# A change to a kernel

A Trainium2 kernel in raw Bass for eight cores. Each change is traced through the code before it is run; then its result is given, and at the end why.

## The inputs

From the reference program:

~~~python
D_MODEL = 1024
BATCH = 8
SEQ = 2048
DEPTH = 1
DEC_BATCH = 128
DEC_SEQ = 1
PAST_LEN = 16384
PAGE_SIZE = 128
POOL_WINDOWS = (2, 4, 8, 16)
N_POOL_GROUPS = len(POOL_WINDOWS)
POOL_WIDTH = D_MODEL // 2
POOL_GROUP = POOL_WIDTH // N_POOL_GROUPS
POOL_STATE = max(POOL_WINDOWS) - 1
GMLP_WIDTH = D_MODEL // 2
N_GMLP_GROUPS = 4
GMLP_GROUP = GMLP_WIDTH // N_GMLP_GROUPS
CHUNK = 128
D_FF = -(-8 * D_MODEL // (3 * 256)) * 256
IN_WIDTH = POOL_WIDTH + 2 * GMLP_WIDTH + 2 * D_MODEL
EPS = 1e-6
kernel_name = "pool_gmlp_gated_hybrid_step"
def setup_inputs(seed: int = 0) -> dict:
    key = jax.random.key(seed)
    ks = jax.random.split(key, 20)
    f32 = jnp.float32
    def nrm(k, shape, scale):
        return jax.random.normal(k, shape, f32) * scale
    def gain(k, shape):
        return 1.0 + 0.02 * jax.random.normal(k, shape, f32)
    return {
        "x_prompt": nrm(ks[0], (BATCH, SEQ, D_MODEL), 1.0),
        "x_sample": nrm(ks[1], (DEC_BATCH, DEC_SEQ, D_MODEL), 1.0),
        "state_pool": nrm(ks[2], (DEPTH, DEC_BATCH, POOL_STATE, POOL_WIDTH), 1.0),
        "w_in": nrm(ks[3], (DEPTH, D_MODEL, IN_WIDTH), D_MODEL ** -0.5),
        "g_mix": gain(ks[4], (DEPTH, D_MODEL)),
        "w_pool": nrm(ks[5], (DEPTH, N_POOL_GROUPS, POOL_GROUP, POOL_GROUP), POOL_GROUP ** -0.5),
        "s_pool": gain(ks[6], (DEPTH, POOL_WIDTH)),
        "w_s": nrm(ks[7], (DEPTH, N_GMLP_GROUPS, CHUNK, CHUNK), CHUNK ** -0.5),
        "b_s": gain(ks[8], (DEPTH, N_GMLP_GROUPS, CHUNK)),
        "g_v": gain(ks[9], (DEPTH, GMLP_WIDTH)),
        "w_pool_out": nrm(ks[10], (DEPTH, POOL_WIDTH, D_MODEL), POOL_WIDTH ** -0.5),
        "w_gmlp_out": nrm(ks[11], (DEPTH, GMLP_WIDTH, D_MODEL), GMLP_WIDTH ** -0.5),
        "w_out": nrm(ks[12], (DEPTH, D_MODEL, D_MODEL), D_MODEL ** -0.5),
        "g_ffn": gain(ks[13], (DEPTH, D_MODEL)),
        "w_gate": nrm(ks[14], (DEPTH, D_MODEL, D_FF), D_MODEL ** -0.5),
        "w_up": nrm(ks[15], (DEPTH, D_MODEL, D_FF), D_MODEL ** -0.5),
        "w_down": nrm(ks[16], (DEPTH, D_FF, D_MODEL), D_FF ** -0.5),
        "g_final": gain(ks[17], (D_MODEL,)),
    }
~~~

## The kernel

This version passes the check below. Parts that the changes do not touch are left out, as marked.

~~~python
import numpy as np
from contextlib import ExitStack
import concourse.bass as bass
import concourse.mybir as mybir
from concourse.bass_utils import run_bass_kernel_spmd
F32 = mybir.dt.float32
F16 = mybir.dt.float16
AF = mybir.ActivationFunctionType
ALU = mybir.AluOpType
D = 1024
DFF = 2816
NF = DFF // 128
SEQ = 2048
NSMP = 16
NCORES = 8
NT = SEQ // 128
TOK = SEQ + NSMP
EPS = 1e-6
XW = 1032
NBANK = 8
ENGS = ('sp', 'pool', 'act', 'dve', 'pe')
NFA = 10
HTOK = TOK // 2
NJ = 3
WJ = HTOK // NJ
NXS = 6
GRAN = 16
LAG = 3000.0
HSL = 1000.0
ENTER = 650.0
LAND = 750.0
C_ID = 0
C_GT = 128
C_BS = 136
C_SM = C_BS + 512
C_IC = C_SM
C_SP = C_IC + 64
C_W00 = C_SP + 4
C_B0 = C_W00 + 4
C_GVT = C_B0 + 4
C_MASK = C_GVT + 4
C_WS = C_MASK + 128
C_STB = C_WS + 512
C_WP = C_STB + 1024
C_SEL = C_WP + 512
C_GV = C_SEL + 128
C_GF = C_GV + 512
C_GN = C_GF + 1024
C_ALL = C_GN + 1024
def unit_list():
    u = []
# ... lines 52 to 55 left out
    for d in range(8):
        if d % 2 == 0:
            u.append(('go', d // 2))
        u += [('ga', d), ('gb', d)]
    u += [('wo', k) for k in range(8)]
    for f in range(NF):
        u += [('wg', f), ('wu', f), ('wd', f)]
    return u
UNITS = unit_list()
UIDX = {u: i for i, u in enumerate(UNITS)}
class PT:
    def __init__(self):
        self.bank = None
        self.ops = []
        self.lw = None
        self.rd = []
class PV:
    def __init__(self, pt, fn):
        self.pt = pt
        self.fn = fn
# ... lines 76 to 78 left out
class Rings:
    def __init__(self):
        self.t = 0.0
        self.q = [[], []]
        self.gate = [0.0, 0.0]
        self.pend = []
    def left(self, i):
        return sum(x[0] * x[1] for x in self.q[i])
    def enter(self, o):
        i = 1 if o.eng == 'pool' else 0
        if not self.q[i]:
            self.gate[i] = self.t + (LAG if self.q[1 - i] else 0.0)
        self.q[i].append([o.nbytes[0], o.nbytes[1], o])
    def add(self, t, o):
        self.pend.append((t, o.i, o))
        self.pend.sort()
    def step(self, limit):
        while True:
            while self.pend and self.pend[0][0] <= self.t:
                self.enter(self.pend.pop(0)[2])
# ... lines 99 to 136 left out
class Prog:
    def __init__(self, PS):
        self.PS = PS
        self.ops = []
        self.lw = {}
        self.rd = {}
        self.gc = {}
        self.untracked = set()
    def r(self, x):
        return x.fn(self.PS[x.pt.bank]) if isinstance(x, PV) else x
# ... lines 147 to 158 left out
        base = int(ap.offset) % dims[0][0]
# ... lines 160 to 167 left out
    def add(self, eng, fn, reads=(), writes=(), dur=100.0, lat=100.0, prio=0.0, dma=None, nbytes=0,
# ... lines 169 to 171 left out
        o.eng, o.fn, o.dur, o.lat, o.prio, o.dma, o.nbytes = eng, fn, dur, lat, prio, dma, nbytes
# ... lines 173 to 220 left out
        return o
    def schedule(self, bank_free0):
        ops = self.ops
        for o in ops:
# ... lines 225 to 239 left out
        def est(o, ready):
            t = max(free[o.eng], ready)
            if o.alloc:
                fb = [bank_free[b] for b in range(NBANK) if bank_pt[b] is None]
                if len(fb) < len(o.alloc):
                    return None
                t = max(t, sorted(fb)[len(o.alloc) - 1])
            return t
        nleft = len(ops)
        def release(o):
            for s in o.succs:
                q = ops[s]
                q.npred -= 1
                if q.npred == 0:
                    rd = 0.0
                    for p in q.preds:
                        if q.eng == 'pe' and ops[p].eng == 'pe':
                            rd = max(rd, ops[p].end)
                        else:
                            rd = max(rd, ops[p].done)
                    cand[q.eng].append((rd + q.margin, s))
# ... lines 261 to 376 left out
    def run(self, eng, e, sems):
        for o in self.order[eng]:
            for (sk, val) in o.waits:
                e.wait_ge(sems[sk], val)
            ins = o.fn(e)
            if o.dma is not None:
                ins.then_inc(sems[o.dma], 16)
            else:
                ins.then_inc(sems['E_' + eng], 1)
def nfree(ap):
    n = 1
    for (_, c) in list(ap.ap)[1:]:
        n *= int(c)
    return n
def build_nc():
    nc = bass.Bass("TRN2", target_bir_lowering=False, dynamic_dma_scratch_size=4096)
    def din(name, shape):
        return nc.dram_tensor(name, list(shape), F32, kind="ExternalInput").ap()
    def dout(name, shape):
        return nc.dram_tensor(name, list(shape), F32, kind="ExternalOutput").ap()
# ... lines 397 to 406 left out
    xd = nc.dram_tensor("xd", [SEQ, D], F32, kind="Internal").ap()
    st3 = st.rearrange("(b k) c -> b k c", k=15)
    es = ExitStack()
    with es:
        def sb(name, shape, dt):
            return es.enter_context(nc.sbuf_tensor(name, list(shape), dt))
# ... lines 413 to 417 left out
        X = sb("X", [128, NXS + 1, XW], F32)
        Fr = sb("Fr", [128, 4472], F32)
# ... lines 420 to 422 left out
        NCOL = 72
# ... lines 424 to 433 left out
        gT = idg[:, 128:136]
# ... lines 435 to 453 left out
        def mt(n):
            a = Mr[:, mo[0]:mo[0] + n]
            mo[0] += n
            return a
# ... lines 458 to 464 left out
        bs_repf = mt(256).bitcast(F16)
        bs_rep = bs_repf.rearrange("p (g i) -> p g i", g=4)
        wsb = mt(528)
        bs_row = wsb[:, 0:512]
        ones = nout[:, 384:512]
        AB = mt(1088).rearrange("p (a t) -> p a t", a=2)
# ... lines 471 to 473 left out
        mgo = M16[:, 17408:17408 + 4096].rearrange("p (g c) -> p g c", g=4)
# ... lines 475 to 478 left out
        hb = [Sx[:, 8 * HTOK + i * 1032:8 * HTOK + i * 1032 + 1024] for i in range(4)]
# ... lines 480 to 482 left out
        PS = [es.enter_context(nc.psum_tensor("ps%d" % i, [128, 512], F32)) for i in range(NBANK)]
        P = Prog(PS)
        P.untracked.add('junk')
        def mm(pt, sl, pairs, prio, start=True, stop=True, after=(), more=False):
            out = PV(pt, sl)
            n = nfree(pairs[0][1])
            rd = [x for pr in pairs for x in pr]
            def fn(e):
                ap = P.r(out)
                ins = None
                for i, (l, rr) in enumerate(pairs):
                    ins = e.matmul(out=ap, lhsT=l, rhs=rr, start=(start and i == 0),
                                   stop=(stop and i == len(pairs) - 1), skip_group_check=more)
                return ins
            f = 4.0 if pairs[0][1].dtype == F32 else 1.0
            per = max(25.0, n / 2.4 * f + 2.5)
            return P.add('pe', fn, reads=rd, writes=[out], dur=per * len(pairs), lat=140.0, prio=prio, after=after)
        def pe_multi(pt, items, prio, per, reads, nmm):
            out = PV(pt, lambda p: p[:, :])
            return P.add('pe', lambda e: items(e, PS[pt.bank]), reads=reads, writes=[out],
                         dur=per * nmm, lat=140.0, prio=prio)
        def act(out, in_, func, prio, scale=1.0, accum=None, n=None):
            reads = [in_] + ([scale] if not isinstance(scale, float) else [])
            writes = [out] + ([accum] if accum is not None else [])
            def fn(e):
                kw = {}
                if accum is not None:
                    kw['accum_out'] = accum
                return e.activation(out=P.r(out), in_=P.r(in_), func=func, scale=scale, **kw)
# ... lines 512 to 516 left out
        def vdur(n, per):
            return n * per + 65.0
        def vtt(out, a, b, op, prio, n, eng='dve', per=1.04, margin=0.0):
            return P.add(eng, lambda e: e.tensor_tensor(out=P.r(out), in0=P.r(a), in1=P.r(b), op=op),
                         reads=[a, b], writes=[out], dur=vdur(n, per), lat=145.0, prio=prio, margin=margin)
        def vhh(out, a, b, op, prio, n, margin=0.0):
            return vtt(out, a, b, op, prio, n, per=0.52, margin=margin)
        def vstt(out, a, sc, b, op0, op1, prio, n):
            rd = [a, b] + ([sc] if not isinstance(sc, float) else [])
            return P.add('dve', lambda e: e.scalar_tensor_tensor(out=P.r(out), in0=P.r(a), scalar=sc,
                                                                 in1=P.r(b), op0=op0, op1=op1),
                         reads=rd, writes=[out], dur=vdur(n, 1.04) + 65.0, lat=145.0, prio=prio)
        def vts(out, a, s1, s2, op0, op1, prio, n):
            rd = [a] + [s for s in (s1, s2) if s is not None and not isinstance(s, float)]
            return P.add('dve', lambda e: e.tensor_scalar(out=P.r(out), in0=P.r(a), scalar1=s1, scalar2=s2,
                                                          op0=op0, op1=op1),
                         reads=rd, writes=[out], dur=vdur(n, 0.6), lat=145.0, prio=prio)
        def vcopy(out, a, prio, n, eng='dve', per=0.6):
            return P.add(eng, lambda e: e.tensor_copy(out=P.r(out), in_=P.r(a)),
                         reads=[a], writes=[out], dur=vdur(n, per), lat=145.0, prio=prio)
        def memset(eng, ap, val, prio=-5.0):
            return P.add(eng, lambda e: e.memset(ap, val), writes=[ap], dur=vdur(nfree(ap), 1.04),
                         lat=145.0, prio=prio)
        def rows(n, b):
            return (max(1.0, n / 16.0), 45.0 + b * 0.04)
        def dma(q, out, in_, sem, nbytes, prio, after=(), tr=False):
            def fn(e):
                if tr:
                    return e.dma_start_transpose(out=out, in_=in_)
                return e.dma_start(out=out, in_=in_)
            return P.add(q, fn, reads=[in_], writes=[out],
                         dur=(570.0 if q == 'pool' else 450.0), lat=0.0, prio=prio, dma=sem, nbytes=nbytes,
                         after=after, margin=(300.0 if q == 'pool' else 0.0))
        where = {}
        def load(u, ap, sem, prio, after=()):
            where[u] = ap
            o_ = dma('pool', ap, wpk[UIDX[u], :, :], sem, rows(128, 4096), prio, after)
            o_.slack = HSL if prio < 0.35 else 0.0
            return o_
        def U(u):
            return where[u]
# ... lines 558 to 560 left out
        def xtile(t):
            return xt_of[t]
        x_dma = {}
        def xload(t, prio, after=()):
            s_ = xtile(t)
            if t < NT:
                o_ = dma('sp', slots[s_][:, 0:D], xp[t * 128:(t + 1) * 128, :], 'x%d' % s_, rows(128, 4096), prio, after)
            else:
                o_ = dma('sp', slots[s_][:NSMP, 0:D], xs[:, :], 'x%d' % s_, rows(16, 4096), prio, after)
            x_dma[t] = o_
        on = memset('dve', ones[0:1, :], 1.0, -9.0)
        xload(0, -10.0)
        dma('act', idg[:, :], cst[:, C_ID:C_ID + 136], 'c0', rows(128, 544), -9.9)
        dma('act', bs_row[0:1, :], cst[0:1, C_BS:C_BS + 512], 'c4', rows(1, 2048), -9.8)
        for t in range(1, NXS):
            xload(t, -10.0 + 0.1 * t)
        wd_ = {}
        for g in range(4):
            wd_[('a', g)] = load(('a', g), Sx[:, g * 1024:(g + 1) * 1024], 'w%d' % g, 0.1 + 0.01 * g)
        for k in range(4):
            wd_[('v', k)] = load(('v', k), Sx[:, 4 * HTOK + k * 1024:4 * HTOK + (k + 1) * 1024], 'w%d' % (4 + k),
                                 0.2 + 0.01 * k)
        for g in range(4):
            wd_[('u', g)] = load(('u', g), spare[:, g, :], 'w%d' % (8 + g), 0.3 + 0.01 * g)
        def cload(dst, c0, n, sem, prio, after, R=128):
            dma('sp', dst, cst[:R, c0:c0 + n], sem, rows(R, 4 * n), prio, after=[after])
        cload(cg, C_SM, 720, 'c3', -9.64, wd_[('a', 2)])
        cload(gv[:NSMP, :], C_GV, 512, 'c2', -9.61, wd_[('u', 2)], NSMP)
        cload(sgf, C_STB, 1664, 'c10', -1.2, wd_[('u', 3)])
        for g in range(4):
            wd_[('po', g)] = load(('po', g), mgo[:, g, :], 'w%d' % (12 + g), 0.4 + 0.01 * g, after=[wd_[('u', 1)]])
        zm = memset('dve', Pr[:, 0, 1408:2048], 0.0, -6.0)
        memset('dve', mhalf[:, :], -0.5)
# ... lines 594 to 597 left out
        vcopy(ident_b[:, :], ident_f, -5, 128)
        act(samT[0:1, 0:8], mhalf[0:1, 0:1].to_broadcast([1, 8]), AF.Square, -9.0, n=8)
        def spread(row, dst, n, prio, after=()):
            for c in range(0, n, 512):
                pt = PT()
                mm(pt, lambda p: p[:, :], [(ones[0:1, :], row[0:1, c:c + 512])], prio, after=after)
                vcopy(dst[:, c:c + 512], PV(pt, lambda p: p[:, :]), prio, 512, per=1.04)
        col = [0]
        def newcol():
            col[0] += 1
            return (col[0] % (NCOL // 4)) * 4
        def rstd(src, R, inv, prio):
            k = newcol()
            n = nfree(src)
            act(junk[:R, 0:n], src, AF.Square, prio, scale=inv, accum=ss[:R, k:k + 1], n=n)
            P.add('pool', lambda e: e.tensor_tensor(out=rs[:R, k:k + 1], in0=ss[:R, k:k + 1],
                                                    in1=mhalf[:R, 0:1], op=ALU.pow),
                  reads=[ss[:R, k:k + 1], mhalf[:R, :]], writes=[rs[:R, k:k + 1]],
                  dur=(560.0 if prio < 100.0 else 850.0), lat=(200.0 if prio < 100.0 else 300.0), prio=-6.0)
            return rs[:R, k:k + 1]
        hbn = [0]
        sca = lambda t: False
        def norm(t, grep, prio, xbar):
            R = 128 if t < NT else NSMP
            xt = slots[xtile(t)]
            r = rstd(xt[:R, 0:D + 1], R, 1.0 / 32.0, prio)
            hi = hbn[0] % len(hb)
            hbn[0] += 1
            if grep is None:
                if sca(t):
                    act(hb[hi][:R, :], xt[:R, 0:D], AF.Copy, prio, scale=r, n=D)
                else:
                    vts(hb[hi][:R, :], xt[:R, 0:D], r, None, ALU.mult, ALU.bypass, prio, D)
            elif grep.dtype == F16:
                act(hb[hi][:R, :], xt[:R, 0:D], AF.Copy, prio, scale=r, n=D)
                vhh(hb[hi][:R, :], hb[hi][:R, :], grep[:R, :], ALU.mult, prio, D)
            dst = hT[:, :, t * 128:t * 128 + R]
            if xbar:
                return dma('sp', dst, hb[hi][:R, :], 't%d' % hi, (64.0, 24.0) if R == 128 else (8.0, 24.0), prio, tr=True)
            pt = PT()
            def trf(e, ps):
                pb = ps[:, :].bitcast(F16).rearrange("p (k t) -> p k t", k=8)
                ins = None
                for kc in range(8):
                    ins = e.transpose(out=pb[:, kc, :R], in_=hb[hi][:R, kc * 128:(kc + 1) * 128],
                                      identity=ident_b[:R, :R])
                return ins
            pe_multi(pt, trf, prio, 57.0 if R == 128 else 25.0, [hb[hi][:R, :], ident_b[:R, :R]], 8)
            src = PV(pt, lambda p: p[:, :].bitcast(F16).rearrange("p (k t) -> p k t", k=8)[:, :, :R])
            if grep is None:
                return vtt(dst, src, gT.rearrange("p (k o) -> p k o", o=1).to_broadcast([128, 8, R]), ALU.mult, prio, 8 * R)
            return act(dst, src, AF.Copy, prio, n=8 * R)
        fv = [0]
        fu = [0]
        gelus = []
        sigs = []
        def table(func, done):
            o_ = act(tmp16[0:1, 0:8], mhalf[0:1, 0:1].to_broadcast([1, 8]), func, -8.0, n=8)
            o_.dur = 1400.0
            o_.preds = sorted(set(o_.preds) | set(q.i for q in done))
            return o_
        def follow(o_, pre):
            o_.preds = sorted(set(o_.preds) | {pre.i})
            return o_
        def a_stage(b, g, segs, prio):
            ai = g % 2
            for (c0, W) in segs:
                pt = PT()
                mm(pt, lambda p, W=W: p[:, :W],
                   [(U(('a', g))[:, k * 128:(k + 1) * 128], hT[:, k, c0:c0 + W]) for k in range(8)], prio)
                lo = 32 + c0 - b * 512
                act(AB[:, ai, lo:lo + W], PV(pt, lambda p, W=W: p[:, :W]), AF.Copy, prio)
        npp_pt = PT()
        def chain(b, g, prio):
            ai = g % 2
            w = 2 ** (g + 1)
            A = AB[:, ai, :]
            L = 512
            dst = pooled[:, g, b * L:(b + 1) * L]
            if g == 0:
                vtt(dst, A[:, 31:31 + L], A[:, 32:32 + L], ALU.subtract, prio, L)
                if b == 0:
                    P.add('dve', lambda e: e.memset(pooled[:, 0, 0:1], 0.0), writes=[pooled[:, 0, 0:1]],
                          dur=70.0, lat=145.0, prio=prio)
            else:
                n = L + w
                d0, d1 = A[:, 32 - w:32 + L], A[:, 32 - 2 * w:32 + L - w]
                W = wsb[:, 16 - w:16 + L]
                P.add('dve', lambda e: e.tensor_tensor_scan(out=W, data0=d0, data1=d1, initial=0.0,
                                                            op0=ALU.add, op1=ALU.subtract),
                      reads=[d0, d1], writes=[W], dur=vdur(n, 2.08), lat=145.0, prio=prio)
                vstt(dst, A[:, 32:32 + L], float(-w), wsb[:, 16:16 + L], ALU.mult, ALU.add, prio, L)
                if b == 0:
                    vtt(tmp16[:, :], wsb[:, 16:32], invcnt[:, g, :], ALU.mult, prio, 16)
                    vstt(pooled[:, g, 0:16], A[:, 32:48], float(-w), tmp16[:, :], ALU.mult, ALU.add, prio, 16)
            if b < 3:
                vcopy(halo[:, g, :], A[:, 16 + L:32 + L], prio, 16)
            else:
                def tr(e, ps):
                    return e.transpose(out=ps[:15, g * 128:(g + 1) * 128], in_=A[:, L + 17:L + 32],
                                       identity=ident_f)
                pe_multi(npp_pt, tr, prio, 230.0, [A[:, L + 17:L + 32], ident_f], 1)
        def chain_sample(g, prio):
            w = 2 ** (g + 1)
            pt = PT()
            mm(pt, lambda p: p[:, 0:NSMP],
               [(stb[:120, i, g * 128:(g + 1) * 128], sel[:120, i, g, :]) for i in range(2)], prio)
            vstt(pooled[:, g, SEQ:TOK], aTs[:, g, :], float(1 - w), PV(pt, lambda p: p[:, 0:NSMP]),
                 ALU.mult, ALU.add, prio, 16)
        def v_tile(t, prio):
            R = 128 if t < NT else NSMP
# ... lines 709 to 727 left out
        def u_sample(prio):
# ... lines 729 to 731 left out
            def um(e, p):
                ins = None
                for g in range(4):
                    for k in range(8):
                        ins = e.matmul(out=p[:, g * 16:(g + 1) * 16], lhsT=uw[g][:, k * 128:(k + 1) * 128], rhs=rh[k],
                                       start=(k == 0), stop=(k == 7))
                return ins
# ... lines 739 to 743 left out
            def trs(e, p):
                ins = None
                for g in range(4):
                    ins = e.transpose(out=p[:, :].bitcast(F16)[:, g * 16:(g + 1) * 16],
                                      in_=vtok[:NSMP, 8, g * 128:(g + 1) * 128], identity=ident_b[:NSMP, :NSMP])
                return ins
            pe_multi(ps, trs, prio, 60.0, [vtok[:NSMP, 8, :], ident_b[:NSMP, :NSMP]], 4)
            s4 = stmp.rearrange("p (g t) -> p g t", g=4)
            bc = lambda c: c.rearrange("p (g o) -> p g o", o=1).to_broadcast([128, 4, 16])
            vtt(s4, PV(ps, lambda p: p[:, :].bitcast(F16)[:, 0:64].rearrange("p (g t) -> p g t", g=4)), bc(w00rep),
                ALU.mult, prio, 64)
            vtt(s4, s4, bc(b0rep), ALU.add, prio, 64)
            vtt(sgT[:, :, SEQ:TOK], s4, fs.rearrange("p (g t) -> p g t", g=4), ALU.mult, prio, 64)
        def a_sample(prio):
            pt = PT()
            rh = [hT[:, k, SEQ:TOK] for k in range(8)]
            aw = [U(('a', g)) for g in range(4)]
            def am(e, p):
                ins = None
                for g in range(4):
                    for k in range(8):
                        ins = e.matmul(out=p[:, g * 16:(g + 1) * 16], lhsT=aw[g][:, k * 128:(k + 1) * 128], rhs=rh[k],
                                       start=(k == 0), stop=(k == 7))
                return ins
            pe_multi(pt, am, prio, 50.0, rh + aw, 32)
            act(aTs[:, :, :], PV(pt, lambda p: p[:, 0:64].rearrange("p (g t) -> p g t", g=4)), AF.Copy, prio, n=64)
        def u_stage(b, g, prio):
# ... lines 771 to 778 left out
            tl = [(4 * b + j) % 8 for j in range(4)]
            def spat(e, p):
                ins = None
                for j, tv in enumerate(tl):
                    ins = e.matmul(out=p[:, j * 128:(j + 1) * 128],
                                   lhsT=vtok[:, tv, g * 128:(g + 1) * 128], rhs=wsT[:, g, :],
                                   start=True, stop=True)
                return ins
            pe_multi(ps, spat, prio, 57.0, [vtok[:, tv, g * 128:(g + 1) * 128] for tv in tl] + [wsT[:, g, :]], 4)
            sv = PV(ps, lambda p: p[:, :].rearrange("p (j i) -> p j i", j=4))
            vstt(sv, sv, gvT[:, g:g + 1], bs_rep[:, g:g + 1, :].to_broadcast([128, 4, 128]), ALU.mult, ALU.add,
                 prio, 512)
            vtt(sgT[:, g, c0:c0 + W], Fb[:, fi, :W], PV(ps, lambda p: p[:, :]), ALU.mult, prio, 512)
        def xl(t):
            xload(t, -10.0 + 0.1 * t)
        for t in range(4):
            norm(t, None, -4.0 + 0.1 * t, False)
            xl(t + NXS)
        xl(NT)
        for g in range(4):
            vtt(wsT[:, g, :], ws_raw[:, g, :], mask, ALU.mult, 8.0, 128, margin=6000.0)
        spread(bs_row, bs_repf, 512, 21.0, [wd_[('a', 3)]])
        for b in range(4):
            base = 100.0 * b
            if b > 0:
                for t in range(4 * b, 4 * b + 4):
                    norm(t, None, base - 85.0 + 0.1 * (t % 4), False)
                    if t + NXS < NT:
                        xl(t + NXS)
            if b == 1:
                norm(NT, None, base + 15.0, False)
                for g in range(4):
                    vts(wpTb[:, g, :], wp_raw[:, g, :], spT[:, g:g + 1], None, ALU.mult, ALU.bypass, base + 50.0, 128)
                for g in range(4):
                    for h in range(2):
                        pt = PT()
                        mm(pt, lambda p: p[:, :], [(wpTb[:, g, :], U(('po', g))[:, h * 512:(h + 1) * 512])], base + 58.0)
                        act(Wp[:, g, h * 512:(h + 1) * 512], PV(pt, lambda p: p[:, :]), AF.Copy, base + 58.0,
                            scale=1.0 / 2 ** (g + 1))
                a_sample(base + 55.0)
            for g in range(4):
                ai = g % 2
                w = 2 ** (g + 1)
                if w < 16:
                    memset('dve', AB[:, ai, 32 - 2 * w:32 - w], 0.0, base + 9.0)
                vcopy(AB[:, ai, 32 - w:32], halo[:, g, 16 - w:16], base + 9.0, 16)
                segs = [[(0, 128), (128, 128), (256, 256)], [(512, 256), (768, 256)], [(1024, 512)], [(1536, 512)]][b]
                a_stage(b, g, segs, base + (10.0 if b < 3 else 20.0) + g)
# ... lines 827 to 829 left out
            if b == 3:
                act(nout[:15, :], PV(npp_pt, lambda p: p[:15, :]), AF.Copy, base + 40.0)
                dma('sp', npp[:, :], nout[:15, :], 'q1', rows(16, 2048), 900)
            if b == 2:
                pt = PT()
                def atr(e, p):
                    ins = None
                    for g in range(4):
                        ins = e.transpose(out=p[:NSMP, g * 128:(g + 1) * 128], in_=aTs[:, g, :],
                                          identity=ident_f)
                    return ins
                pe_multi(pt, atr, base + 28.0, 230.0, [aTs[:, :, :], ident_f], 4)
                act(nout[:NSMP, :], PV(pt, lambda p: p[:NSMP, :]), AF.Copy, base + 28.0)
                dma('sp', nps[:, 14, :], nout[:NSMP, :], 'q2', rows(16, 2048), 900)
            for t in range(4 * b, 4 * b + 4):
                v_tile(t, base + (20.0 if b < 3 else 10.0) + 0.1 * (t % 4))
# ... lines 846 to 851 left out
        def blk(j):
            return slice(WJ * j, WJ * (j + 1)), slice(HTOK + WJ * j, HTOK + WJ * (j + 1))
        def ssum(j, prio, margin=0.0):
            c1, c2 = blk(j)
            A11, A12, A21, A22 = hT[:, 0:4, c1], hT[:, 4:8, c1], hT[:, 0:4, c2], hT[:, 4:8, c2]
            S1, S2, S4 = [Sj[j][:, q, :, :] for q in range(3)]
            vhh(S1, A21, A22, ALU.add, prio, 4 * WJ, margin)
            vhh(S2, S1, A11, ALU.subtract, prio, 4 * WJ)
            vhh(A21, A11, A21, ALU.subtract, prio, 4 * WJ)
            vhh(S4, A12, S2, ALU.subtract, prio, 4 * WJ)
        def a_ops(j):
            c1, c2 = blk(j)
            return {'A11': [hT[:, k, c1] for k in range(4)], 'A12': [hT[:, k, c1] for k in range(4, 8)],
                    'A22': [hT[:, k, c2] for k in range(4, 8)], 'S1': [Sj[j][:, 0, k, :] for k in range(4)],
                    'S2': [Sj[j][:, 1, k, :] for k in range(4)], 'S3': [hT[:, k, c2] for k in range(4)],
                    'S4': [Sj[j][:, 2, k, :] for k in range(4)]}
        def ring_load(u0, u1, s, prio, after=(), tprio=None):
            load(u0, Rg[:, s, 0:1024], 'r%da' % s, prio, after)
            ld = load(u1, Rg[:, s, 1024:2048], 'r%db' % s, prio, after)
            r = Rg[:, s, :]
            B11, B21, B12, B22 = r[:, 0:512], r[:, 512:1024], r[:, 1024:1536], r[:, 1536:2048]
            T1, T2, T4 = r[:, 2048:2560], r[:, 2560:3072], r[:, 3072:3584]
            prio = tprio or prio
            vhh(T1, B12, B11, ALU.subtract, prio, 512, 3000.0)
            vhh(T2, B22, T1, ALU.subtract, prio, 512)
            vhh(B12, B22, B12, ALU.subtract, prio, 512)
            vhh(T4, B21, T2, ALU.subtract, prio, 512)
            sp = lambda a: [a[:, k * 128:(k + 1) * 128] for k in range(4)]
            return {'B11': sp(B11), 'B21': sp(B21), 'B22': sp(B22), 'T1': sp(T1), 'T2': sp(T2), 'T3': sp(B12), 'T4': sp(T4), 'ld': ld}
        tails = [[], []]
        def product(A, B, tm, sl, prio, hook):
            b1, b3, b4 = PT(), PT(), PT()
            v1, v3, v4 = PV(b1, sl), PV(b3, sl), PV(b4, sl)
            def pr(a, b):
                return [(x, y) if tm else (y, x) for x, y in zip(A[a], B[b])]
            p1 = mm(b1, sl, pr('A11', 'B11'), prio, after=tails[-2])
            hook('P1', v1)
            p5 = mm(b3, sl, pr('S1', 'T1'), prio, after=[p1])
            mm(b1, sl, pr('S2', 'T2'), prio - 0.3, start=False, more=True)
            hook('U2', v1)
            p2 = mm(b4, sl, pr('A12', 'B21'), prio, after=[p1])
            hook('C11', v4)
            mm(b1, sl, pr('S3', 'T3'), prio - 0.3, start=False, more=True)
            hook('U3', v1)
            hook('C22', v3)
            p4 = mm(b1, sl, pr('A22', 'T4'), prio - 0.3, start=False, more=True)
            hook('C21', v1)
            p3 = mm(b3, sl, pr('S4', 'B22'), prio - 0.2, start=False, more=True)
            hook('C12', v3)
            tails.append([p3, p4])
# ... lines 902 to 905 left out
        def gate_unit(d, j, B, pr):
            c1, c2 = blk(j)
            ub = un[0] % 2
            un[0] += 1
            t1, t2, t3 = tb[3 * ub:3 * ub + 3]
            h = hp[4 * ub:4 * ub + 4]
            def hook(w, v):
                if w == 'P1':
                    act(t1, v, AF.Copy, pr, n=WJ)
                elif w == 'U2':
                    act(t2, v, AF.Copy, pr, n=WJ)
                elif w == 'U3':
                    act(t3, v, AF.Copy, pr, n=WJ)
                elif w == 'C21':
                    sigs.append(follow(act(h[2], v, AF.Sigmoid, pr, n=WJ), sig0))
                else:
                    t, s = {'C11': (t1, h[0]), 'C12': (t2, h[1]), 'C22': (t3, h[3])}[w]
                    vtt(t, t, v, ALU.add, pr, WJ)
                    sigs.append(follow(act(s, t, AF.Sigmoid, pr, n=WJ), sig0))
            dep = product(a_ops(j), B, False, full, pr, hook)
            dl = d % 2
            for i, c in enumerate((c1, c2)):
                pP, pQ = PT(), PT()
                mm(pP, full, [(Wp[:, g, d * 128:(d + 1) * 128], pooled[:, g, c]) for g in range(4)], pr + 0.4, after=dep)
                vtt(h[2 * i], h[2 * i], PV(pP, full), ALU.mult, pr, WJ)
                mm(pQ, full, [(U(('go', d // 2))[:, k * 256 + dl * 128:k * 256 + dl * 128 + 128], sgT[:, k, c])
                              for k in range(4)], pr + 0.4, after=dep)
                vtt(h[2 * i + 1], h[2 * i + 1], PV(pQ, full), ALU.mult, pr, WJ)
                vhh(merged[:, d, c], h[2 * i], h[2 * i + 1], ALU.add, pr, WJ)
        Gl = []
        for g in range(4):
            Gl.append(load(('go', g), mgo[:, g, :], 'w%d' % (12 + g), 990.0 + g))
        Bd = {}
        for j in range(NJ):
            ssum(j, 995.0 + j)
        dma('sp', nps[:, 0:14, :], st3[:, 1:15, :], 'q0', rows(16, 28672), 999.0, after=[Gl[3]])
        for d in range(3):
            Bd[d] = ring_load(('ga', d), ('gb', d), d, 0.6 + 0.01 * d, [wd_[('po', 3)]], 996.0 + d)
        for j in range(NJ):
            for d in range(3):
                gate_unit(d, j, Bd[d], 1000.0 + 3 * j + d)
        for k in range(4):
            load(('wo', k), spare[:, k, :], 'w%d' % (8 + k), 1900.0 + k)
        load(('wo', 4), mgo[:, 0, :], 'w12', 1901.0)
        for d in range(3, 8):
            Bd[d] = ring_load(('ga', d), ('gb', d), d % 3, 1000.0 + 10 * d)
            for j in range(NJ):
                gate_unit(d, j, Bd[d], 1000.0 + 10 * d + j)
            if d % 2 == 1:
                wo7 = load(('wo', 4 + d // 2), mgo[:, d // 2, :], 'w%d' % (12 + d // 2), 1900.0 + d)
        ringn = [8]
        def ffn_load(f, prio):
            s = f % 3
            return ring_load(('wg', f), ('wu', f), s, prio)
        dma('pool', gffn, cst[:, C_GF:C_GF + 1024], 'c5', rows(128, 4096), 1900, after=[x_dma[NT - 1]])
        def sample_mm(steps, nst, rd, prio):
            pt = PT()
            def f(e, p):
                ins = None
                for dd in range(8):
                    ls = steps(dd)
                    for i, (l, r) in enumerate(ls):
                        ins = e.matmul(out=p[:, dd * 16:(dd + 1) * 16], lhsT=l, rhs=r,
                                       start=(i == 0), stop=(i == len(ls) - 1))
                return ins
            pe_multi(pt, f, prio, 40.0, rd, 8 * nst)
            return PV(pt, lambda p: p[:, 0:128])
        def sample_back(src, prio):
            for h in range(2):
                pt = PT()
                def f(e, p, h=h):
                    ins = None
                    for q in range(4):
                        dd = 4 * h + q
                        ins = e.transpose(out=p[:NSMP, q * 128:(q + 1) * 128], in_=src[:, dd * 16:(dd + 1) * 16],
                                          identity=ident_f)
                    return ins
                pe_multi(pt, f, prio, 230.0, [src, ident_f], 4)
                xv = X[:NSMP, NXS, h * 512:(h + 1) * 512]
                vtt(xv, xv, PV(pt, lambda p: p[:NSMP, :]), ALU.add, prio, 512)
        stored = {}
        wo_order = [0, 8, 1, 9, 2, 10, NT, 3, 11, 4, 12, 5, 13, 6, 14, 7, 15]
        for i, t in enumerate([0, 8, 1, 9, 2, 10]):
            xt_of[t] = i
        for i, t in enumerate([3, 11, 4, 12, 5, 13, 6, 14, 7, 15]):
            xt_of[t] = NXS + 1 + i
        def xstore(t, prio, o_):
            stored[t] = dma('sp', xd[t * 128:(t + 1) * 128, :], slots[xtile(t)][:, 0:D], 'x%d' % xtile(t), rows(128, 4096), prio,
                            after=[o_])
        for n_, t in enumerate(wo_order):
            pr = 2000.0 + 10.0 * n_
            if t < NT:
                xload(t, 1950.0 + n_, [wo7] if n_ > 6 else ())
                xv_ = slots[xtile(t)]
                if xtile(t) > NXS:
                    memset('dve', xv_[:, D:D + 1], 32.0 * EPS ** 0.5, pr)
                for h in range(2):
                    pt = PT()
                    pairs = [(merged[:, k, t * 128:(t + 1) * 128], U(('wo', k))[:, h * 512:(h + 1) * 512])
                             for k in range(8)]
                    if n_ < 4:
                        mm(pt, lambda p: p[:, :], pairs[:7], 2000.0 + n_, stop=False)
                        mm(pt, lambda p: p[:, :], pairs[7:], pr, start=False)
                    else:
                        mm(pt, lambda p: p[:, :], pairs, pr)
                    xv = xv_[:, h * 512:(h + 1) * 512]
                    vtt(xv, xv, PV(pt, lambda p: p[:, :]), ALU.add, pr, 512)
            else:
                wo_l = [U(('wo', k)) for k in range(8)]
                mg = [merged[:, k, SEQ:TOK] for k in range(8)]
                pv = sample_mm(lambda dd: [(wo_l[k][:, dd * 128:(dd + 1) * 128], mg[k]) for k in range(8)], 8,
                               wo_l + mg, pr)
                act(samT[:, :], pv, AF.Copy, pr, n=128)
                sample_back(samT[:, :], pr)
            tlast = norm(t, gffn, pr + 1.0, t < NT)
            if t < NT and 6 < n_ < 10:
                xstore(t, pr + 100.0, tlast)
        for n_, t in enumerate(wo_order):
            if 10 <= n_ < 12:
                xstore(t, 2200.0 + n_, tlast)
        sil0 = table(AF.Silu, sigs)
        def ffn_unit(row, j, B, pr):
# ... lines 1028 to 1032 left out
            def hook(w, v):
# ... lines 1034 to 1039 left out
                elif w == 'C11':
                    vtt(t1, t1, v, ALU.add, pr, WJ)
                    follow(act(h[0], t1, AF.Silu, pr, n=WJ), sil0)
                elif w == 'C22':
                    vtt(h[3], t3, v, ALU.add, pr, WJ)
                elif w == 'C21':
                    follow(act(h[2], v, AF.Silu, pr, n=WJ), sil0)
                    vhh(Pr[:, row, c2], h[2], h[3], ALU.mult, pr, WJ)
                else:
                    vtt(h[1], t2, v, ALU.add, pr, WJ)
                    vhh(Pr[:, row, c1], h[0], h[1], ALU.mult, pr, WJ)
            product(a_ops(j), B, False, full, pr, hook)
        def wd_load(nf, fr, prio, lds):
            hh = nf // 2
            T = [M16[:, nf * 1024 + q * hh * 512:nf * 1024 + (q + 1) * hh * 512].rearrange("p (i c) -> p i c", i=hh)
                 for q in range(3)]
            raw = [M16[:, r * 1024:(r + 1) * 1024] for r in range(nf)]
            B = {n: [] for n in ('B11', 'B21', 'B22', 'T1', 'T2', 'T3', 'T4')}
            for i in range(hh):
                after = [lds[min(i // 2, 2)]]
                load(('wd', fr[i]), raw[i], 'd%d' % i, prio + 0.01 * i, after)
                load(('wd', fr[i + hh]), raw[i + hh], 'd%d' % (i + hh), prio + 0.01 * i, after)
                B11, B12 = raw[i][:, 0:512], raw[i][:, 512:1024]
                B21, B22 = raw[i + hh][:, 0:512], raw[i + hh][:, 512:1024]
                T1, T2, T4 = [T[q][:, i, :] for q in range(3)]
                vhh(T1, B12, B11, ALU.subtract, prio + 0.5, 512, 6000.0)
                vhh(T2, B22, T1, ALU.subtract, prio + 0.5, 512, 6000.0)
                vhh(B12, B22, B12, ALU.subtract, prio + 0.5, 512)
                vhh(T4, B21, T2, ALU.subtract, prio + 0.5, 512, 6000.0)
                for n, a in (('B11', B11), ('B21', B21), ('B22', B22), ('T1', T1), ('T2', T2), ('T3', B12), ('T4', T4)):
                    B[n].append(a)
            return raw, B
        def down_sample(nf, raw, first, prio):
            hh = nf // 2
            sm, ng = sneg[:, 0, 0:hh, :], sneg[:, 1, 0:hh, :]
            a1, a2 = Pr[:, 0:hh, SEQ:TOK], Pr[:, hh:nf, SEQ:TOK]
            vhh(sm, a1, a2, ALU.add, prio, 96)
            vts(ng, a1, -1.0, None, ALU.mult, ALU.bypass, prio, 96)
            def steps(dd):
                c = slice(dd * 128, (dd + 1) * 128)
                if dd < 4:
                    return [(raw[r][:, c], Pr[:, r, SEQ:TOK]) for r in range(nf)]
                return [(raw[i + hh][:, c], sm[:, i, :]) for i in range(hh)] + [(raw[i][:, c], ng[:, i, :]) for i in range(hh)]
            pv = sample_mm(steps, nf, raw + [sm, ng, a1, a2], prio)
            if first:
                act(samT[:, :], pv, AF.Copy, prio, n=128)
            else:
                vtt(samT[:, :], samT[:, :], pv, ALU.add, prio, 128)
        keep = [[0, 8, 1, 9, 2, 10], []]
        freed = []
        def down_pair(nf, t, B, sbuf, prio, last, hold):
# ... lines 1091 to 1093 left out
            s1, s2, s4 = sbuf
            vhh(s1, A21, A22, ALU.add, prio - 5.0, hh * 128)
            vhh(s2, s1, A11, ALU.subtract, prio - 5.0, hh * 128)
            vhh(A21, A11, A21, ALU.subtract, prio - 5.0, hh * 128)
            vhh(s4, A12, s2, ALU.subtract, prio - 5.0, hh * 128)
            sp = lambda a: [a[:, i, :] for i in range(hh)]
            A = {'A11': sp(A11), 'A12': sp(A12), 'A22': sp(A22), 'S1': sp(s1), 'S2': sp(s2), 'S3': sp(A21), 'S4': sp(s4)}
            for tt in (t, t + 8):
                if tt in keep[0]:
                    keep[0].remove(tt)
                else:
                    s_ = xt_of[tt] = (NXS + 11 + tt // 8) if not last and t == 3 else freed.pop(0)
                    x_dma[tt] = dma('sp', slots[s_][:, 0:D], xd[tt * 128:(tt + 1) * 128, :], 'x%d' % s_, rows(128, 4096),
                                    prio - 6.0, after=[stored[tt]])
            xa, xb = slots[xt_of[t]], slots[xt_of[t + 8]]
            lo, hi = slice(0, 512), slice(512, 1024)
            dst = {'P1': xa[:, lo], 'U2': xa[:, hi], 'C11': xa[:, lo], 'U3': xb[:, hi], 'C22': xb[:, hi],
                   'C21': xb[:, lo], 'C12': xa[:, hi]}
            def hook(w, v):
                x_ = dst[w]
                o_ = vtt(x_, x_, v, ALU.add, prio, 512)
                if last and w in ('C22', 'C12') and t == pair_orders[1][-1]:
                    for q in late[2 * (w == 'C12'):]:
                        q.preds = sorted(set(q.preds + [o_.i]))
            product(A, B, True, lambda p: p[:, :], prio, hook)
            for tt in (t + 8, t):
                xv = slots[xt_of[tt]]
# ... lines 1121 to 1124 left out
                else:
                    stored[tt] = dma('sp', xd[tt * 128:(tt + 1) * 128, :], xv[:, 0:D], 'x%d' % xt_of[tt], rows(128, 4096), prio + 1.0)
                if not hold and xt_of[tt] <= NXS:
                    freed.append(xt_of[tt])
        late = []
        def final_norm(t, pr, split=False, two=False):
            R = 128 if t < NT else NSMP
            xv = slots[xtile(t)][:R, :]
            dstd = yp[t * 128:(t + 1) * 128, :] if t < NT else ys[:, :]
            if not split:
                r = rstd(xv[:, 0:D + 1], R, 1.0 / 32.0, pr)
                for h in range(2 if two else 1):
                    c = slice(512 * h, 512 * h + 512) if two else slice(0, D)
                    o_ = vstt(xv[:, c], xv[:, c], r, gfin[:R, c], ALU.mult, ALU.mult, pr, nfree(xv[:, c]))
                    if two:
                        late.append(o_)
                dma('sp', dstd, xv[:, 0:D], 'o%d' % xtile(t), rows(128, 4096), pr)
                return
            ks = [newcol(), newcol()]
            for h, c in enumerate((slice(0, 512), slice(512, D + 1))):
                n = c.stop - c.start
                act(junk[:R, 0:n], xv[:, c], AF.Square, pr, scale=1.0 / 32.0, accum=ss[:R, ks[h]:ks[h] + 1], n=n)
            k0, k1 = ks
            vtt(ss[:R, k1:k1 + 1], ss[:R, k0:k0 + 1], ss[:R, k1:k1 + 1], ALU.add, -6.0, 1)
            P.add('pool', lambda e: e.tensor_tensor(out=rs[:R, k1:k1 + 1], in0=ss[:R, k1:k1 + 1],
                                                    in1=mhalf[:R, 0:1], op=ALU.pow),
                  reads=[ss[:R, k1:k1 + 1], mhalf[:R, :]], writes=[rs[:R, k1:k1 + 1]],
                  dur=560.0, lat=150.0, prio=-6.0)
            for h in range(2):
                c = slice(512 * h, 512 * h + 512)
                vstt(xv[:, c], xv[:, c], rs[:R, k1:k1 + 1], gfin[:R, c], ALU.mult, ALU.mult, pr, 512)
                dma('sp' if h == 0 else 'act', dstd[:, c], xv[:, c], 'o%d' % (30 + 2 * (t // 8) + h), rows(128, 2048), pr)
        base = 3000.0
        groups = [(0, NFA), (NFA, NF - NFA)]
        pair_orders = [[0, 1, 2, 3, 4, 5, 6, 7], [7, 6, 5, 4, 3, 2, 1, 0]]
        for gi, (f0, nf) in enumerate(groups):
# ... lines 1161 to 1165 left out
            Bf = {}
            n_ = 0
            wd = None
            for part in parts:
                bm = part is parts[-1] or (gi == 0 and part is parts[0])
                seqn = [(f, j) for j in ((2, 1, 0) if gi == 1 else range(NJ)) for f in part] if bm else [(f, j) for f in part for j in range(NJ)]
                if bm:
                    for f in part:
                        Bf[f] = ffn_load(f, base + 3 * n_)
                for (f, j) in seqn:
                    if gi == 0 and n_ < 9 and f == part[0]:
                        ssum(j, 2990.0 + j, 3500.0)
                    if f not in Bf:
                        Bf[f] = ffn_load(f, base + n_)
                        if gi == 0 and f == 3:
                            for i_ in range(12, 17):
                                xstore(wo_order[i_], 2990.0 + i_, Bf[f]['ld'])
                    ffn_unit(row(f), j, Bf[f], base + n_)
                    n_ += 1
                    if n_ == (19 if gi == 0 else 16):
                        raw, B = wd_load(nf, fr, base + 40.0, [Bf[f_]['ld'] for f_ in ((4, 5, 6) if gi == 0 else (13, 14, 15))])
            base += 100.0
            hh = nf // 2
            if gi == 0:
                fa = M16[:, 17920:17920 + 1920].rearrange("p (q i c) -> p q i c", q=3, i=5)
                fb_ = Fr[:, 3440:3440 + 960].bitcast(F16).rearrange("p (q i c) -> p q i c", q=3, i=5)
                sbufs = [[b_[:, q, :, :] for q in range(3)] for b_ in (fa, fb_)]
            else:
                sbufs = [[hT[:, 0:6, c_:c_ + 128] for c_ in cs] for cs in ((2 * WJ, 2 * WJ + 128, HTOK + 2 * WJ), (WJ, WJ + 128, HTOK + WJ))]
                dma('sp', gfin, cst[:, C_GN:C_GN + 1024], 'c6', rows(128, 4096), base - 60.0)
            if last:
                keep[0] = keep[1]
            for n_, t in enumerate(pair_orders[gi]):
                down_pair(nf, t, B, sbufs[n_ % 2], base + 10.0 * n_, last, gi == 0 and n_ >= 5)
                if n_ == 5:
                    down_sample(nf, raw, not last, base + 10.0 * n_ + 5.0)
                    if last:
                        sample_back(samT[:, :], base + 10.0 * n_ + 6.0)
                        final_norm(NT, base + 10.0 * n_ + 7.0)
            base += 100.0
        P.schedule([0.0] * 7 + [50000.0])
        z = Pr[:, 0, 1408:2048]
        pe = []
        t_ = 2000.0
        warm = []
        for o_ in P.order['pe']:
            if o_.start < 45000.0:
                gap = o_.start - t_
                n_ = int((gap - 700.0) / (430.0 if t_ < 6000.0 else 235.0)) if gap > 700.0 else 0
                if n_ > 0:
                    w_ = Op()
                    w_.loose = False
                    w_.i = len(P.ops)
                    P.ops.append(w_)
                    def wf(e, n_=n_):
                        ins = None
                        for _ in range(n_):
                            ins = e.matmul(out=PS[7][:, :], lhsT=z[:, 512:640], rhs=z[:, 0:512], start=True, stop=True)
                        return ins
                    w_.eng, w_.fn, w_.preds, w_.alloc, w_.dma = 'pe', wf, [zm.i], [], None
                    w_.start, w_.done, w_.pts = t_, t_, []
                    warm.append((o_, w_))
                    pe.append(w_)
            pe.append(o_)
            t_ = o_.end
        P.order['pe'] = pe
        before = {o_.i: w_ for (o_, w_) in warm}
        gl = []
        for o_ in P.glob:
            if o_.i in before:
                gl.append(before[o_.i])
            gl.append(o_)
        P.glob = gl
        P.resolve()
        keys = ['E_' + e for e in ('pool', 'act', 'dve', 'pe')] + sorted(P.cnt.keys())
        sems = {}
        for key in keys:
            sems[key] = es.enter_context(nc.semaphore(key))
        with nc.Block() as block:
            @block.sync
            def _(e):
                P.run('sp', e, sems)
                for key in sorted(P.cnt):
                    if key[0] in 'oq':
                        e.wait_ge(sems[key], P.cnt[key])
            @block.gpsimd
            def _(e):
                P.run('pool', e, sems)
            @block.scalar
            def _(e):
                P.run('act', e, sems)
            @block.vector
            def _(e):
                P.run('dve', e, sems)
            @block.tensor
            def _(e):
                P.run('pe', e, sems)
    build_nc.prog = P
    return nc
def _tables():
# ... lines 1266 to 1269 left out
    for g in range(4):
        w = 2 ** (g + 1)
        for t in range(16):
            invcnt[:, g, t] = w / min(w, t + 1)
        for bl in range(8):
            for k in range(15):
# ... lines 1276 to 1279 left out
def _pack(w_in, w_po, w_go, w_out, w_gate, w_up, w_down):
    wpk = np.empty((len(UNITS), 128, 1024), dtype=np.float32)
    wi = w_in.reshape(8, 128, 3584)
    kcol = lambda w, c0: w[:, :, c0:c0 + 128].transpose(1, 0, 2).reshape(128, 1024)
# ... lines 1284 to 1309 left out
_NC_CACHE = {}
# ... lines 1311 to 1325 left out
    base = np.zeros((128, C_ALL), dtype=np.float32)
# ... lines 1327 to 1360 left out
~~~

## The check

Each version is built for the chip and then run in the instruction-level simulator with its race detector on. The run must end, and the outputs must be finite and agree with the reference within bounds. A version can fail by a data race, a semaphore race, a deadlock, NaN or inf, wrong values, a read of memory that it has not written, or a refusal by the build. The simulator fills memory that was never written with NaN and refuses most reads of bytes that still belong to an earlier tile.

## Change 1, to the kernel above

~~~diff
--- before.py
+++ after.py
@@ -27,6 +27,9 @@
 GRAN = 16
 LAG = 3000.0
 HSL = 1000.0
+BK7 = 22000.0
+WDM = 10000.0
+XB = 12
 ENTER = 650.0
 LAND = 750.0
 C_ID = 0
@@ -621,7 +624,7 @@
             R = 128 if t < NT else NSMP
             xt = slots[xtile(t)]
             r = rstd(xt[:R, 0:D + 1], R, 1.0 / 32.0, prio)
-            hi = hbn[0] % len(hb)
+            hi = hbn[0] % (len(hb) if grep is None else 4)
             hbn[0] += 1
             if grep is None:
                 if sca(t):
@@ -633,7 +636,10 @@
                 vhh(hb[hi][:R, :], hb[hi][:R, :], grep[:R, :], ALU.mult, prio, D)
             dst = hT[:, :, t * 128:t * 128 + R]
             if xbar:
-                return dma('sp', dst, hb[hi][:R, :], 't%d' % hi, (64.0, 24.0) if R == 128 else (8.0, 24.0), prio, tr=True)
+                o_ = dma('sp', dst, hb[hi][:R, :], 't%d' % hi, (64.0, 24.0) if R == 128 else (8.0, 24.0), prio, tr=True)
+                if grep is None:
+                    vtt(dst, dst, gT.rearrange("p (k o) -> p k o", o=1).to_broadcast([128, 8, R]), ALU.mult, prio, 8 * R)
+                return o_
             pt = PT()
             def trf(e, ps):
                 pb = ps[:, :].bitcast(F16).rearrange("p (k t) -> p k t", k=8)
@@ -797,12 +803,12 @@
         xl(NT)
         for g in range(4):
             vtt(wsT[:, g, :], ws_raw[:, g, :], mask, ALU.mult, 8.0, 128, margin=6000.0)
-        spread(bs_row, bs_repf, 512, 21.0, [wd_[('a', 3)]])
+        spread(bs_row, bs_repf, 512, -8.0)
         for b in range(4):
             base = 100.0 * b
             if b > 0:
                 for t in range(4 * b, 4 * b + 4):
-                    norm(t, None, base - 85.0 + 0.1 * (t % 4), False)
+                    nlast = norm(t, None, base - (85.0 if t < XB else 160.0) + 0.1 * (t % 4), t >= XB)
                     if t + NXS < NT:
                         xl(t + NXS)
             if b == 1:
@@ -947,12 +953,13 @@
         for k in range(4):
             load(('wo', k), spare[:, k, :], 'w%d' % (8 + k), 1900.0 + k)
         load(('wo', 4), mgo[:, 0, :], 'w12', 1901.0)
+        wo7 = load(('wo', 7), Fr[:, 3952:3952 + 512].bitcast(F16), 'w16', 1903.5)
         for d in range(3, 8):
             Bd[d] = ring_load(('ga', d), ('gb', d), d % 3, 1000.0 + 10 * d)
             for j in range(NJ):
                 gate_unit(d, j, Bd[d], 1000.0 + 10 * d + j)
-            if d % 2 == 1:
-                wo7 = load(('wo', 4 + d // 2), mgo[:, d // 2, :], 'w%d' % (12 + d // 2), 1900.0 + d)
+            if d in (3, 5):
+                load(('wo', 4 + d // 2), mgo[:, d // 2, :], 'w%d' % (12 + d // 2), 1900.0 + d)
         ringn = [8]
         def ffn_load(f, prio):
             s = f % 3
@@ -995,7 +1002,7 @@
         for n_, t in enumerate(wo_order):
             pr = 2000.0 + 10.0 * n_
             if t < NT:
-                xload(t, 1950.0 + n_, [wo7] if n_ > 6 else ())
+                xload(t, 1950.0 + n_, [wo7] if n_ > 6 else [nlast])
                 xv_ = slots[xtile(t)]
                 if xtile(t) > NXS:
                     memset('dve', xv_[:, D:D + 1], 32.0 * EPS ** 0.5, pr)
@@ -1003,7 +1010,7 @@
                     pt = PT()
                     pairs = [(merged[:, k, t * 128:(t + 1) * 128], U(('wo', k))[:, h * 512:(h + 1) * 512])
                              for k in range(8)]
-                    if n_ < 4:
+                    if n_ < 0:
                         mm(pt, lambda p: p[:, :], pairs[:7], 2000.0 + n_, stop=False)
                         mm(pt, lambda p: p[:, :], pairs[7:], pr, start=False)
                     else:
@@ -1062,10 +1069,10 @@
                 B11, B12 = raw[i][:, 0:512], raw[i][:, 512:1024]
                 B21, B22 = raw[i + hh][:, 0:512], raw[i + hh][:, 512:1024]
                 T1, T2, T4 = [T[q][:, i, :] for q in range(3)]
-                vhh(T1, B12, B11, ALU.subtract, prio + 0.5, 512, 6000.0)
-                vhh(T2, B22, T1, ALU.subtract, prio + 0.5, 512, 6000.0)
+                vhh(T1, B12, B11, ALU.subtract, prio + 0.5, 512, WDM)
+                vhh(T2, B22, T1, ALU.subtract, prio + 0.5, 512, WDM)
                 vhh(B12, B22, B12, ALU.subtract, prio + 0.5, 512)
-                vhh(T4, B21, T2, ALU.subtract, prio + 0.5, 512, 6000.0)
+                vhh(T4, B21, T2, ALU.subtract, prio + 0.5, 512, WDM)
                 for n, a in (('B11', B11), ('B21', B21), ('B22', B22), ('T1', T1), ('T2', T2), ('T3', B12), ('T4', T4)):
                     B[n].append(a)
             return raw, B
@@ -1203,13 +1210,13 @@
                         sample_back(samT[:, :], base + 10.0 * n_ + 6.0)
                         final_norm(NT, base + 10.0 * n_ + 7.0)
             base += 100.0
-        P.schedule([0.0] * 7 + [50000.0])
+        P.schedule([0.0] * 7 + [BK7])
         z = Pr[:, 0, 1408:2048]
         pe = []
         t_ = 2000.0
         warm = []
         for o_ in P.order['pe']:
-            if o_.start < 45000.0:
+            if o_.start < min(BK7 - 1000.0, 45000.0):
                 gap = o_.start - t_
                 n_ = int((gap - 700.0) / (430.0 if t_ < 6000.0 else 235.0)) if gap > 700.0 else 0
                 if n_ > 0:
~~~

### Trace

1. The diff, in order:
- Constants `BK7`, `WDM` and `XB`.
- `norm`: `hi` is taken modulo 4 when `grep` is given.
- `norm`, xbar branch: when `grep is None`, an in-place `vtt` on `dst` (a slice of `hT`) by `gT` follows the transpose.
- `spread` of `bs_row`: priority −8 and no `after`.
- Tiles t ≥ 12 take the DMA transpose; `nlast` is recorded.
- `('wo', 7)` moves from `mgo[:, 3, :]` to `Fr[:, 3952:4464]`, semaphore `w16`, before the d = 3..7 loop.
- `load` of wo5 and wo6 only at d = 3 and 5.
- First `wo` xloads get `[nlast]`.
- `n_ < 0` disables the split matmul.
- `wd_load` margins become `WDM`.
- Bank 7 opens at 22000, and warm-up stops at 21000.

2. `hi` and the `hb` buffers. The printed list has four entries, 1024 fp16 wide at step 1032, from Sx column 8256. Lines 480-482 are left out, so the list may be longer. For `grep is None` the index is unchanged from before; FFN norms stay in 0..3, all printed entries. Could a semaphore `t%d` have two transposes in flight? A second transpose from one `hb[hi]` follows a new write into it, and that write follows the first transpose's read through `reads=[in_]`. The second increment therefore comes after the first has reached its full 16. No shared wait results.

3. The new xbar path. For b = 3, t = 12..15, `dst = hT[:, :, 1536:1664]` up to `[1920:2048]`. The transpose takes `hb[hi][:128, :]`, 128 × 1024, 2-byte, into `[128, 8, 128]` in SBUF: the same call and shape that the FFN norms already use. It is issued with `dma('sp', ..., tr=True)`, HWDGE, as the Trainium skill's DMA page requires. That page also warns that transposes from two streams corrupt each other; every printed `tr=True` is on `'sp'`, so there is one stream. The row pitch of `hT`, if it is TOK = 2064 fp16, is 4128 bytes, a multiple of 32, and the column starts are multiples of 256 bytes.

4. Is the in-place multiply ordered? `vtt(dst, dst, gT..., ALU.mult)` has reads `[dst, gT]` and writes `[dst]`. `add` is partly left out, but every operation is given to it through `reads` and `writes`, so read-after-write on the DMA's bytes is recorded. `a_stage` for b = 3 reads `hT[:, k, 1536:2048]` after all four norms in program order, hence after the multiply. The function returns `o_`, the DMA, not the multiply; `nlast` is used only as an `after`, so the earlier completion is not relied on for data.

5. Values. Before, `hb` (x·r in fp16) went through a PE transpose and was multiplied by `gT` out of PSUM. Now the transposed fp16 value is multiplied by the same `gT` from SBUF: partition p, chunk k gets `gT[p, k]` in both. Two SBUF inputs both span 128 partitions, so they start in the same quadrant. Equal result.

6. `spread` early. Its matmul reads `ones[0:1, :]` (memset at −9) and `bs_row[0:1, ...]` (DMA `c4`); both are in `reads`. n = 512 gives one trip: one `PT`, one `vcopy` into `bs_repf`. Does dropping `after` lose a data edge? `wd_[('a', 3)]` wrote Sx, which this code does not read. The later overwrite of `bs_row` by `chain` through `wsb[:, 16 - w:16 + L]` comes later in program order, and its write is declared. The edge dropped was pacing.

7. `('wo', 7)` in `Fr`. 512 fp32 columns bitcast to fp16 are 1024 elements, matching one unit; 4464 ≤ 4472. It is a pool DMA, so the cast from fp32 input is allowed. What else lives in 3952..4464 between the load and its last reader? The gate buffers are partly left out, but six `t` tiles of 344 fp32 take 2064 columns and eight `h` tiles of 344 fp16 take 1376: 3440 together, exactly where `fb_` begins. A `gffn` of 1024 fp16 would take 512 columns, and 3440 + 512 = 3952. This sum suggests a free range; the placement itself is not printed. `fb_` does overlap (3440..4400), but its writes in `down_pair` come after the `wo` matmuls in program order and are declared.

8. The other `wo` units: wo0..3 go to `spare`, wo4 to `mgo[:, 0]`. At d = 3, 4 + 1 = 5 goes to `mgo[:, 1]` after go1's last use (d = 3). At d = 5, wo6 goes to `mgo[:, 2]` after go2's last use. wo7 is loaded once. All eight names exist in `where` before the first `U(('wo', k))`. The semaphore `w16` enters `P.cnt` like every other DMA key, and `sems` is built from those keys.

9. The xload edges. n_ = 0..5 follow `nlast`; n_ = 7..16 follow `wo7`; n_ = 6 is NT, which skips this branch. Both are operations created earlier, so no cycle arises. Could an earlier `wo7` let an xload land on live bytes? Slots above NXS are written by `dma` with `writes=[out]`, after all gate units in program order, so byte tracking still holds them. The lost edge was not the only one.

10. `if n_ < 0` is never true: each half `h` of a tile has one group of eight matmuls with `start` and `stop` set in one operation. That leaves no half-open group. `WDM` feeds only `margin`, which shifts readiness estimates.

11. Bank 7. `bank_free0[7]` is 22000. The warm-up matmuls write `PS[7]` untracked, but are inserted only before PE operations with `o_.start < 21000`. `est` returns `max(free, ready)` raised to the bank's free time, so a real operation on bank 7 starts at 22000 or later and stands after every warm one in `P.order['pe']`. The Trainium skill's TensorE page says matmuls start and complete in program order, so a late warm-up write cannot fall on a real result. Readers of bank 7 follow a real matmul. The bodies of `schedule` and `resolve` are partly left out.

12. `z` is zeroed by `zm`, and the warm operations wait on `zm.i`. Their window shrinks from 45000 to 21000, so no later writer of `Pr[:, 0, 1408:2048]` meets a new reader.

13. Weighing. No certain fault was found. The riskiest new access is wo7 in `Fr[:, 3952:4464]`, since a buffer in unprinted lines written by gates d ≥ 3 would overwrite it and give wrong values; the 3440 + 512 layout speaks against that. Next is the in-place multiply on `hT`, closed by its declared reads and writes. The forecast is that the version should pass.

Verdict before the run: it passes the check (chance of passing: 84 in 100).

### Result

The version passed the check. It also gave the right result on a Trainium2 chip.

## Why change 1 passed

A near version failed with a semaphore race:

~~~text
SemaphoreRace: Pool (I-367) increments semaphore 156:w15 from 32 to 48 and is not ordered after SP (I-87)'s wait for it >= 32, which can be met by Pool (I-361) (incremented it to 32) and also by this update: on hardware the wait may pass after either.
~~~

From that version to this one:

~~~diff
--- before.py
+++ after.py
@@ -954,5 +954,5 @@
             load(('wo', k), spare[:, k, :], 'w%d' % (8 + k), 1900.0 + k)
         load(('wo', 4), mgo[:, 0, :], 'w12', 1901.0)
-        wo7 = load(('wo', 7), Fr[:, 3952:3952 + 512].bitcast(F16), 'w15', 1903.5)
+        wo7 = load(('wo', 7), Fr[:, 3952:3952 + 512].bitcast(F16), 'w16', 1903.5)
         for d in range(3, 8):
             Bd[d] = ring_load(('ga', d), ('gb', d), d % 3, 1000.0 + 10 * d)
~~~

The easiest place to break was the semaphore of the moved `('wo', 7)` load. Printed code already uses `w15` twice: `('po', 3)` brings it to 16 and `('go', 3)` to 32, both through `'w%d' % (12 + g)`. SP's `nps[:, 0:14, :]` copy carries `after=[Gl[3]]`, so it is likely I-87, waiting for 32.

In the near version wo7 used `'w15'` too and wrote `Fr`, whose bytes have nothing to do with `mgo[:, 3, :]`. The message shows the result: Pool I-367 takes the count from 32 to 48, ordered neither after SP's wait nor after the increments it counted, so that wait can be met by either update. I-361 is likely the go3 load and I-367 the wo7 load.

The deciding line is `Fr[:, 3952:3952 + 512].bitcast(F16), 'w16', 1903.5`. Among printed lines only this load uses `w16`, so `w15` ends at 32.

The unchanged kernel also put wo7 on `w15`, but wrote `mgo[:, 3, :]` after the d = 7 gates that read go3. That byte dependency put the load after gates that had waited for go3, and so after the increments that SP's wait counted, which is enough.

The rule behind the message, for a `>=` wait as here: an increment that can also meet the wait must be ordered after it or after the increments that the wait counted.

The trace in hindsight. The forecast was right. The nearest step to the real risk was 8, which only said that `w16` "enters `P.cnt` like every other DMA key"; it did not ask why a new semaphore was needed, nor follow SP's wait behind `after=[Gl[3]]`. Byte ordering, which steps 7 to 9 relied on, would not have exposed the near version's fault. Step 2's conclusion held, and its argument was enough: a second increment of `t%d` that is ordered after the first need not be ordered after every engine's wait on the first. Step 7 rested on an inferred layout of `Fr`, step 2 on the partly printed `hb`, and step 11 on left-out parts of `schedule` and `resolve`; the pass in the simulator and the right result on the chip settle these doubts for this version.

To carry over. When a DMA load is moved to another buffer, check every wait on the semaphore it increments: the old buffer's dependencies may have been what placed that increment after another engine's wait, or after the increments that the wait counted.
